# A change to a kernel

A Trainium2 kernel in Tile for eight cores. Each change is traced through the code before it is run; then its result is given, and at the end why.

## The inputs

From the reference program:

~~~python
D_MODEL = 1024
BATCH = 1
SEQ = 256
DEPTH = 2
MEM_LEN = 256
POOL_WIDTH = D_MODEL // 2
POOL_GROUPS = 4
POOL_WINDOWS = (2, 4, 8, 16)
POOL_GROUP_IN = POOL_WIDTH // POOL_GROUPS
POOL_GROUP_OUT = D_MODEL // POOL_GROUPS
CONV_WIDTH = D_MODEL // 2
CONV_KERNEL = 31
IN_COLS = POOL_WIDTH + 2 * CONV_WIDTH + 2 * D_MODEL
N_XHEADS = 4
XHEAD_DIM = D_MODEL // N_XHEADS
D_FF = 2816
N_EXPERTS = 8
TOP_K = 2
N_DENSE = (DEPTH + 1) // 2
N_MOE = DEPTH // 2
EPS = 1e-6
kernel_name = "hybrid_pool_conformer_xattn_moe_trunk"
_drawn_inputs = setup_float32
def setup_float32(seed: int = 0) -> dict:
    key = jax.random.key(0)
    ks = iter(jax.random.split(key, 32))
    f32 = jnp.float32
    def w(shape, fan_in):
        return jax.random.normal(next(ks), shape, f32) * (fan_in ** -0.5)
    def gain(shape):
        return 1.0 + 0.01 * jax.random.normal(next(ks), shape, f32)
    def bias(shape):
        return 0.01 * jax.random.normal(next(ks), shape, f32)
    return {
        "x": jax.random.normal(next(ks), (BATCH, SEQ, D_MODEL), f32),
        "mem": jax.random.normal(next(ks), (BATCH, MEM_LEN, D_MODEL), f32),
        "g_mix": gain((DEPTH, D_MODEL)),
        "w_in": w((DEPTH, D_MODEL, IN_COLS), D_MODEL),
        "w_pool": w((DEPTH, POOL_GROUPS, POOL_GROUP_IN, POOL_GROUP_OUT), POOL_GROUP_IN),
        "pool_scale": 1.0 + 0.02 * jax.random.normal(next(ks), (DEPTH, D_MODEL), f32),
        "w_dw": w((DEPTH, CONV_KERNEL, 1, CONV_WIDTH), CONV_KERNEL),
        "b_dw": bias((DEPTH, CONV_WIDTH)),
        "conv_ln_g": gain((DEPTH, CONV_WIDTH)),
        "conv_ln_b": bias((DEPTH, CONV_WIDTH)),
        "w_conv_out": w((DEPTH, CONV_WIDTH, D_MODEL), CONV_WIDTH),
        "w_mix_out": w((DEPTH, D_MODEL, D_MODEL), D_MODEL),
        "g_xattn": gain((DEPTH, D_MODEL)),
        "g_mem": gain((DEPTH, D_MODEL)),
        "w_xq": w((DEPTH, D_MODEL, D_MODEL), D_MODEL),
        "w_xkv": w((DEPTH, D_MODEL, 2 * D_MODEL), D_MODEL),
        "w_xo": w((DEPTH, D_MODEL, D_MODEL), D_MODEL),
        "g_ffn": gain((DEPTH, D_MODEL)),
        "w_ffn_gu": w((N_DENSE, D_MODEL, 2 * D_FF), D_MODEL),
        "w_ffn_down": w((N_DENSE, D_FF, D_MODEL), D_FF),
        "w_router": w((N_MOE, D_MODEL, N_EXPERTS), D_MODEL),
        "b_router": bias((N_MOE, N_EXPERTS)),
        "w_moe_gu": w((N_MOE, N_EXPERTS, D_MODEL, 2 * D_FF), D_MODEL),
        "w_moe_down": w((N_MOE, N_EXPERTS, D_FF, D_MODEL), D_FF),
        "g_final": gain((D_MODEL,)),
    }
def setup_float32(seed=0):
    import zlib
    import numpy as np
    out = dict(_drawn_inputs(seed))
    spreads = {}
    factors = {'g_mix': 3.067,
     'conv_ln_g': 6.317,
     'conv_ln_b': 4.026,
     'g_xattn': 8.0,
     'g_mem': 8.0,
     'g_final': 185.002,
     'g_ffn': 8.0,
     'b_router': 64.0}
    for name, (base, spread) in spreads.items():
        noise = np.random.default_rng([zlib.crc32(name.encode()), seed]).standard_normal(out[name].shape)
        drawn = base * np.exp(spread * noise) if base else spread * noise
        out[name] = jnp.asarray(drawn.astype(out[name].dtype))
    for name, factor in factors.items():
        out[name] = (out[name] * factor).astype(out[name].dtype)
    return out
def setup_inputs():
    return {k: jnp.asarray(v).astype(jnp.bfloat16) for k, v in setup_float32(0).items()}
~~~

## The kernel

This version passes the check below. Parts that the changes do not touch are left out, as marked.

~~~python
import concourse.bass as bass
import concourse.tile as tile
from concourse import mybir
C8 = ("core_a", "core_b", "hbm")
C4 = ("core_a", "core_b")
BF = mybir.dt.bfloat16
F32 = mybir.dt.float32
FH = mybir.dt.float16
I32 = mybir.dt.int32
ACT = mybir.ActivationFunctionType
ALU = mybir.AluOpType
AX = mybir.AxisListType
GROUPS = [list(range(8))]
EPS = 1e-6
NF = 11
CAP = 128
# ... lines 17 to 37 left out
def kernel(tc, ins, outs):
    nc = tc.nc
    V, S, P, T = nc.vector, nc.scalar, nc.gpsimd, nc.tensor
    dma = nc.sync.dma_start
# ... lines 42 to 44 left out
    half = nc.tensor.partition_id() % 2
    from contextlib import ExitStack
    with ExitStack() as es:
        const = es.enter_context(tc.sbuf_pool(name="const", bufs=1))
        wp = es.enter_context(tc.sbuf_pool(name="wp", bufs=1))
        act = es.enter_context(tc.sbuf_pool(name="act", bufs=1))
        ev2 = es.enter_context(tc.sbuf_pool(name="ev2", bufs=2))
        psp = es.enter_context(tc.psum_pool(name="psp", bufs=6))
        psy = es.enter_context(tc.psum_pool(name="psy", bufs=1))
        def ps(shape, dt=F32):
            n = 1
            for d in shape[1:]:
                n *= d
            t = psp.tile([128, 512 if dt == F32 else 1024], dt, tag="ps", name="ps")
            v = t[0:shape[0], 0:n]
            if len(shape) == 3:
                v = v.rearrange("p (a b) -> p a b", a=shape[1])
# ... lines 62 to 64 left out
        def sb(pool, shape, dt, tag, **kw):
            _n[0] += 1
            if pool is ev2:
                n = 1
                for d in shape[1:]:
                    n *= d
                n *= 4 if dt == F32 else 2
                if n in SHARED:
                    return pool.tile(shape, dt, tag=f"t{n}", bufs=SHARED[n], name=f"{tag}_{_n[0]}")
            return pool.tile(shape, dt, tag=tag, name=f"{tag}_{_n[0]}", **kw)
        queue = []
        def feed(budget, marker=None):
            while queue and budget > 0:
                us, fn = queue.pop(0)
                budget -= us
                d = fn()
                if marker is not None:
                    tc.add_manual_dep(d.ins, marker.ins.name,
                                      mybir.DependencyInfo(mybir.DependencyClass.Sync, mybir.DependencyReason.DATA),
                                      reason="weights behind the exchange")
        def gather(items, budget=0, between=()):
            with tc.collective(replica_groups=GROUPS, shared_outs=[o for o, *_ in items], sems=len(items)) as cc:
                todo = []
                for (o, i, mode, pat), sem in zip(items, cc.sems):
                    inc = cc.remote_dma_broadcast_einops(o, i, remote_sem=sem, **{mode: pat})
                    todo.append((sem, inc, o))
                trig = cc.last_trigger
                for i, (sem, inc, o) in enumerate(todo):
                    cc.wait_inc(sem, inc, acquire=[o])
                    if i < len(between):
                        between[i]()
            feed(budget, trig)
        AG = "R p f -> S p R f"
# ... lines 98 to 148 stand in the diff
                    W[l][key] = big(shape, "w_in")
                elif key in "kvq":
                    W[l][key] = small(shape, "w_" + key)
                else:
                    W[l][key] = sb(wp, shape, BF, "w_" + key)
            return W[l][key]
        def queue_in(l):
            src = ins["w_in"][l].rearrange("(k p) c -> p k c", p=128)
            for a, b, o in ((128, 192, pid * 64 + 512), (192, 256, pid * 64 + 1024), (256, 384, pid * 128 + 1536),
                            (384, 512, pid * 128 + 2560), (0, 128, grp * 128)):
                later((b - a) / 128 * 1.46, lambda a=a, b=b, o=o: dma(new(l, "in", [128, 8, 512])[:, :, a:b], src[:, :, ds(o, b - a)]))
            later(0.2, lambda: dma(new(l, "pool", [128, 128])[:], ins["w_pool"][l, 0]))
        def queue_kv(l):
            src = ins["w_xkv"][l].rearrange("(k p) c -> p k c", p=128)
            for i, key in enumerate("kv"):
                later(1.56, lambda i=i, key=key: dma(new(l, key, [128, 8, 256])[:], src[:, :, ds(grp * 256 + i * 1024, 256)]))
        def queue_out(l):
            for h in range(2):
                later(0.75, lambda h=h: dma(new(l, "pw", [128, 8, 128])[h * 64:h * 64 + 64],
                                            ins["w_conv_out"][l].rearrange("(k p) c -> p k c", p=64)))
            later(1.46, lambda: dma(new(l, "mix", [128, 8, 128])[:], ins["w_mix_out"][l].rearrange("(k p) c -> p k c", p=128)))
        def queue_qo(l):
            later(1.56, lambda: dma(new(l, "q", [128, 8, 256])[:], ins["w_xq"][l].rearrange("(k p) c -> p k c", p=128)))
            later(1.46, lambda: dma(new(l, "o", [128, 8, 128])[:], ins["w_xo"][l].rearrange("(k p) c -> p k c", p=128)))
        FT = [(0, 128), (128, 128), (256, 96)]
        wgu, wdn = [], []
        def ffn_up(j):
            wgu.append(big([128, 8, 352], "wgu"))
            src = ins["w_ffn_gu"][0].rearrange("(k p) c -> p k c", p=128)
            return dma(wgu[j][:], src[:, :, ds(pid * 352 + j * 2816, 352)])
        def ffn_down(j):
            wdn.append(small([128, 2, 1024], "wdn"))
            if j == 0:
                return dma(wdn[0][:], ins["w_ffn_down"][0, 0:256, :].rearrange("(t p) c -> p t c", p=128))
            return dma(wdn[1][0:96, 0, :], ins["w_ffn_down"][0, 256:352, :])
# ... lines 184 to 189 left out
        def moe_dma(i, part):
            if i not in moe_w:
                moe_w[i] = (big([128, 8, 2, 256], "mgu"), small([128, 2, 1024], "mdn"))
            a, b = moe_w[i]
            c0 = (i % NF) * 256
            if part < 2:
                src = ins["w_moe_gu"][0, 0].rearrange("(k p) c -> p k c", p=128)
                return dma(a[:, :, part, :], src[:, :, part * 2816 + c0:part * 2816 + c0 + 256])
            return dma(b[:], ins["w_moe_down"][0, 0, c0:c0 + 256, :].rearrange("(t p) c -> p t c", p=128))
        def queue_moe(i):
# ... lines 200 to 210 stand in the diff
        queue_ffn()
        ones_f = const.tile([128, 128], F32, name="ones_f")
        P.memset(ones_f[:], 1.0)
        ident_f = const.tile([128, 128], F32, name="ident_f")
        P.affine_select(ident_f[:], ones_f[:], [[-1, 128]], ALU.is_equal, 0.0, base=0, channel_multiplier=1)
        ident = const.tile([128, 128], BF, name="ident")
        P.tensor_copy(ident[:], ident_f[:])
        ident_h = const.tile([128, 128], FH, name="ident_h")
        P.tensor_copy(ident_h[:], ident_f[:])
        tri = const.tile([128, 128], BF, name="tri")
        P.affine_select(tri[:], ones_f[:], [[1, 128]], ALU.is_gt, 0.0, base=0, channel_multiplier=-1)
        mhalf = const.tile([128, 2], F32, name="mhalf")
        P.memset(mhalf[:], -0.5)
        ones = const.tile([128, 128], BF, name="ones")
        P.memset(ones[:], 1.0)
        inv1024 = const.tile([8, 1], F32, name="inv1024")
        P.memset(inv1024[:], 1.0 / 1024.0)
        blk512 = const.tile([128, 2, 64], F32, name="blk512")
        P.memset(blk512[:], 0.0)
        for q in range(2):
            P.memset(blk512[q * 64:q * 64 + 64, q, :], 1.0 / 512.0)
        iota_i = const.tile([128, 256], I32, name="iota_i")
# ... lines 233 to 239 stand in the diff
            V.tensor_copy(vt[i][:], p)
        def col(key, i=0, n=1, p=128):
            part, row = R[key]
            return vt[part][0:p, row + i:row + i + n]
        xT = const.tile([128, 256], F32, name="xT")
# ... lines 245 to 248 left out
        turn(0)
# ... lines 250 to 252 left out
        def pair_tiles(p, shape):
            return [sb(act, [p] + shape, BF, "XP", bufs=4) for h in range(2)]
        def warm(n):
            w = psy.tile([128, 512], F32, name="warm", tag="y0")
            for i in range(n):
                T.matmul(w[:, 0:256], ones[:], warm_x[:], start=True, stop=True)
        def send_x(gcol, pair=True, budget=0, filler=None, between=None):
            if pair:
                xg = [sb(ev2, [128, 256], BF, "xg") for h in range(2)]
                XG = pair_tiles(128, [8, 256])
            else:
                xg = [sb(ev2, [128, 256], FH, "xg")]
                XG = [sb(act, [128, 8, 256], FH, "XP", bufs=4)]
            V.tensor_scalar(xg[0][:], xT[:], gcol, None, op0=ALU.mult)
            sq = sb(ev2, [128, 256], F32, "sq32")
            S.activation(sq[:], xT[:], ACT.Square)
            if pair:
                V.scalar_tensor_tensor(xg[1][:], xT[:], gcol, xg[0][:], op0=ALU.mult, op1=ALU.subtract)
            stp = ps([1, 256])
            T.matmul(stp, ones_f[:, 0:1], sq[:], start=True, stop=True)
            st = sb(ev2, [1, 256], F32, "st")
            V.tensor_copy(st[:], stp)
            ST = sb(ev2, [8, 256], F32, "ST")
            items = [(XG[0][:], xg[0][:], "repeat", AG), (ST[:], st[:], "repeat", "R p f -> S (R p) f")]
            if pair:
                items.append((XG[1][:], xg[1][:], "repeat", AG))
            if filler:
                filler()
            gather(items, budget, [(lambda f=f: f(XG, ST)) for f in between or ()])
            return XG, ST
        def mm_pair(out, w, X, x=lambda X, k: X[:, k, :], hs=(0, 1), ks=range(8)):
            for h in hs:
                for k in ks:
                    T.matmul(out, w(k), x(X[h], k), start=k == 0 and h == 0, stop=k == 7 and h == 1)
        def rsqrt(o, v):
            p, n = v.shape
            V.tensor_scalar(o, v, EPS, None, op0=ALU.add)
            P.tensor_tensor(o, o, mhalf[0:p, 0:n], op=ALU.pow)
        HALVES = [slice(0, 128), slice(128, 256)]
        def rstd_cols(ST, own=False):
            n = 1 if own else 2
            p = ps([128, n])
            for i, s in enumerate(HALVES):
                if own:
                    T.matmul(p, ST[:, s], inv_half[0:8, i:i + 1], start=i == 0, stop=i == 1)
                else:
                    T.matmul(p[:, i:i + 1], ST[:, s], inv1024[0:8, 0:1], start=True, stop=True)
# ... lines 300 to 307 left out
        def rows_bc(dgs):
            o = ps([128, 256])
            T.matmul(o, ones_f[:], dgs[:].rearrange("p t f -> p (t f)"), start=True, stop=True)
            rbc = sb(ev2, [128, 256], F32, "rbc")
# ... lines 312 to 323 stand in the diff
            for k in range(8):
                T.transpose(mp[:, k, :], mn[:, k * 128:(k + 1) * 128], ident_f[0:32, 0:32])
            mt = const.tile([128, 8, 32], F32, name="mt")
            V.tensor_copy(mt[:], mp)
            out = []
            for l in range(2):
                m32 = sb(ev2, [128, 8, 32], F32, "m32")
                V.tensor_tensor(m32[:], mt[:], col("g_mem", l * 8, 8).unsqueeze(2).broadcast_to([128, 8, 32]), op=ALU.mult)
                m = [const.tile([128, 8, 32], FH, name=f"m{l}{h}") for h in range(2)]
                split(m[0][:], m[1][:], m32[:])
                out.append(m)
            return out
        def gather_mem(m, l, budget):
            f = lambda a: a.rearrange("p k t -> p (k t)")
            gather([(MG[l][h][:].rearrange("p r k t -> p r (k t)"), f(m[l][h][:]), "repeat", AG) for h in range(2)], budget)
        KT = [const.tile([128, 2, 2, 256], BF, name=f"KT{l}") for l in range(2)]
        VV = [const.tile([128, 2, 256], FH, name=f"VV{l}") for l in range(2)]
        def keys(l, d):
            p = ps([128, 256])
            mm_pair(p, lambda k: W[l]["k"][:, k, d * 128:(d + 1) * 128], MG[l], lambda X, k: X[:, :, k, :])
            return lambda: split(KT[l][:, d, 0], KT[l][:, d, 1], p)
        def values(l, m):
            p = ps([128, 256])
            for k in range(8):
                T.matmul(p, C["mv"][:, k, m * 128:(m + 1) * 128], W[l]["v"][:, k, :], start=k == 0, stop=k == 7)
            S.copy(VV[l][:, m, :], p)
        diag = []
        C = {}
        def make_diag(l):
            dg = const.tile([128, 16, 128], BF, name=f"diag{l}")
            wd = const.tile([128, 32], F32, name=f"wd{l}")
            V.tensor_scalar(wd[:], col(f"dw{l}", 0, 32), 0.5, None, op0=ALU.mult)
            for q in range(2):
                V.tensor_tensor(dg[:, :, q * 64:q * 64 + 64], id2[:].unsqueeze(1).broadcast_to([128, 16, 64]),
# ... lines 358 to 372 stand in the diff
                V.tensor_scalar(lt[:], dif_f[:], win[:, st:st + 1], None, op0=ALU.is_lt)
# ... lines 374 to 380 stand in the diff
            gcols = lambda j: lambda k: W[l]["in"][:, k, 256 + j * 128:384 + j * 128]
# ... lines 382 to 391 stand in the diff
            if extra:
                extra()
            mm_pair(w["ab"], abw, XG, hs=(1,))
            ab, rtok = w["ab"], w["rtok"]
            rbc = rows_bc(w["dgs"])
            mm_pair(gp[0], gcols(0), XG, hs=(1,))
            a_s = sb(ev2, [64, 256], F32, "a_s")
            b_s = sb(ev2, [64, 256], F32, "b_s")
            V.tensor_tensor(b_s[:], ab[64:128, :], rbc[64:128, :], op=ALU.mult)
            S.activation(b_s[:], b_s[:], ACT.Tanh, scale=0.5)
            V.tensor_tensor(a_s[:], ab[0:64, :], rbc[0:64, :], op=ALU.mult)
# ... lines 403 to 406 left out
            V.scalar_tensor_tensor(u32[:], b_s[:], 1.0, a_s[:], op0=ALU.add, op1=ALU.mult)
            V.tensor_copy(U[0][0:64, 30:286], u32[:])
            S.copy(U[0][64:128, 29:285], u32[:])
# ... lines 410 to 412 left out
            mm_pair(gp[1], gcols(1), XG, hs=(0,))
# ... lines 414 to 417 left out
                             start=h == 0 and j == 0, stop=h == 1 and j == 15)
            gates = [sb(act, [128, 256], F32, f"gate{j}") for j in range(2)]
            V.tensor_tensor(gates[0][:], gp[0], rbc[:], op=ALU.mult)
            S.activation(gates[0][:], gates[0][:], ACT.Tanh, scale=0.5)
# ... lines 422 to 431 stand in the diff
                for t, h, k in ups[a:b]:
                    T.matmul(up[:, t, :], XG[h][:, k, t * 128:(t + 1) * 128], W[l]["in"][:, k, 0:128],
                             start=k == 0 and h == 0, stop=k == 7 and h == 1)
            us = sb(ev2, [128, 2, 2, 128], BF, "us")
            def us_lo(t):
                V.scalar_tensor_tensor(us[:, 1, t, :], up[:, t, :], rtok[:, t:t + 1], us[:, 0, t, :],
# ... lines 438 to 440 left out
            V.tensor_reduce(sr[:], CV[:].rearrange("p r m -> p m r"), axis=AX.X, op=ALU.add)
# ... lines 442 to 444 left out
            V.tensor_tensor(xc[:], CV[:], mu.unsqueeze(1).broadcast_to([128, 8, 16]), op=ALU.subtract)
            up_mm(6, 16)
            xs = sb(ev2, [128, 8, 16], F32, "xs")
            S.activation(xs[:], xc[:], ACT.Square)
            S.mul(us[:, 0, 0, :], up[:, 0, :], rtok[:, 0:1])
            bc = lambda key: col(key, l * 8, 8).unsqueeze(2).broadcast_to([128, 8, 16])
            V.tensor_tensor(xc[:], xc[:], bc("ln_g"), op=ALU.mult)
# ... lines 452 to 458 left out
            S.mul(us[:, 0, 1, :], up[:, 1, :], rtok[:, 1:2])
            rcb = sb(ev2, [16, 2, 64], F32, "rcb")
            V.tensor_copy(rcb[:], rc[:].unsqueeze(2).broadcast_to([16, 2, 64]))
            rs = ps([128, 16])
            T.matmul(rs, rcb[:].rearrange("p a b -> p (a b)"), ident_f[0:16, 0:16], start=True, stop=True)
            V.tensor_tensor(xc[:], xc[:], rs.unsqueeze(1).broadcast_to([128, 8, 16]), op=ALU.mult)
            V.tensor_tensor(xc[:], xc[:], bc("ln_b"), op=ALU.add)
            th = sb(ev2, [128, 8, 16], F32, "th")
            S.activation(th[:], xc[:], ACT.Tanh, scale=0.5)
            us_lo(1)
            v32 = sb(ev2, [128, 128], F32, "v32")
            V.scalar_tensor_tensor(v32[:].rearrange("p (k t) -> p k t", k=8), th[:], 1.0, xc[:], op0=ALU.add, op1=ALU.mult)
# ... lines 471 to 477 stand in the diff
                for t in range(2):
                    T.matmul(pp, us[:, h, t, :], C["band"][:, t, :], start=h == 0 and t == 0, stop=h == 1 and t == 1)
            if l == 1:
                k0 = keys(l, 0)
            pl = sb(ev2, [128, 2, 256], BF, "pl")
            pl32 = sb(ev2, [128, 256], F32, "pl32")
            V.tensor_tensor(pl32[:], pp, C["icnt"][:], op=ALU.mult)
# ... lines 485 to 489 left out
            S.mul(ys[:], yp, ps_scale[:, l:l + 1])
            zp = sb(act, [128, 256], F32, "zp")
            V.scalar_tensor_tensor(zp[:], gates[0][:], 1.0, ys[:], op0=ALU.add, op1=ALU.mult)
            k0()
            VG = [sb(act, [128, 8, 8, 16], BF, f"VG{h}") for h in range(2)]
            yc = [ps([128, 128]) for q in range(2)]
            def pw(h):
# ... lines 497 to 503 stand in the diff
            for q in range(2):
                V.scalar_tensor_tensor(par(z1)[:, q, :], par(gates[1])[:, q, :], 1.0, yc[q], op0=ALU.add, op1=ALU.mult)
            z = [sb(ev2, [128, 256], BF, "z") for h in range(2)]
            V.scalar_tensor_tensor(z[0][:], z1[:], 0.25, zp[:], op0=ALU.mult, op1=ALU.add)
            z32 = sb(ev2, [128, 256], F32, "z32")
            V.scalar_tensor_tensor(z32[:], z1[:], 0.25, zp[:], op0=ALU.mult, op1=ALU.add)
            V.tensor_tensor(z[1][:], z32[:], z[0][:], op=ALU.subtract)
            mv = sb(act, [128, 8, 256], FH, "mv")
            S.copy(mv[:].rearrange("p k (r t) -> p k r t", r=8), MG[l][0][:].rearrange("p r k t -> p k r t"))
            C["mv"] = mv
            k1 = keys(l, 1)
            k1()
# ... lines 516 to 524 stand in the diff
                    mm_pair(w["qp"][d], lambda k: W[l]["q"][:, k, d * 128:(d + 1) * 128], XG,
# ... lines 526 to 540 stand in the diff
            V.tensor_scalar(sm[:, 0:1], rt[:, 0:1], 0.0625, None, op0=ALU.mult)
            qs = sb(ev2, [128, 2, 2, 128], BF, "qs")
            for d in range(2):
                S.copy(qs[:, 0, d, :], qp[d])
                V.tensor_tensor(qs[:, 1, d, :], qp[d], qs[:, 0, d, :], op=ALU.subtract)
            sp = ps([128, 256])
# ... lines 547 to 553 stand in the diff
            S.activation(pe[:], sp, ACT.Exp, bias=sm[:, 2:3], scale=sm[:, 0:1], accum_out=sm[:, 3:4])
            V.reciprocal(sm[:, 3:4], sm[:, 3:4])
            pb = sb(ev2, [128, 256], FH, "pb")
            V.tensor_scalar(pb[:], pe[:], sm[:, 3:4], None, op0=ALU.mult)
# ... lines 558 to 563 left out
            for d in range(2):
                for m in range(2):
                    T.matmul(op[:, d, :], VV[l][:, m, d * 128:(d + 1) * 128], pts[:, m, :], start=m == 0, stop=m == 1)
            os_ = sb(ev2, [128, 2, 128], FH, "os")
# ... lines 568 to 574 stand in the diff
                    i = h * 2 + d
                    T.matmul(xd, W[l]["o"][:, i, :], OG[:, 2 * h:2 * h + 2, d, :], start=i == 0, stop=i == 7)
            V.tensor_tensor(xT[:], xT[:], xd, op=ALU.add)
        def reduce_features(Y, budget=0):
            YR = sb(ev2, [128, 8, 256], Y.dtype, "AG")
            gather([(YR[:], Y[:], "rearrange", "R p S f -> S p R f")], budget)
# ... lines 581 to 583 left out
            V.tensor_tensor(xT[:], xT[:], p, op=ALU.add)
        def ffn():
            w = {}
            def up(XG, t, j):
                f0, fn = FT[t]
                p = ps([fn, 256])
# ... lines 590 to 604 stand in the diff
                if t < 2:
                    nxt = up(XG, t + 1, 0)
                if t == 0:
                    rbc = rows_bc(w["dgs"])
                gs = sb(ev2, [128, 256], F32, "f_g")
                V.tensor_tensor(gs[0:fn], g, rbc[0:fn], op=ALU.mult)
                th = sb(ev2, [128, 256], F32, "f_t")
# ... lines 612 to 619 stand in the diff
                for t, (f0, fn) in enumerate(FT):
                    for f in range(4):
                        T.matmul(py[f], wdn[t // 2][0:fn, t % 2, (f4 + f) * 128:(f4 + f + 1) * 128], hT[0:fn, t, :],
                                 start=t == 0, stop=t == 2)
                for f in range(4):
                    if f % 2:
                        S.mul(Y[:, f4 + f, :], py[f], 32.0)
                    else:
                        V.tensor_scalar(Y[:, f4 + f, :], py[f], 32.0, None, op0=ALU.mult)
            warm(8)
            reduce_features(Y)
        def moe():
            xg = sb(ev2, [128, 256], F32, "xg32")
            V.tensor_scalar(xg[:], xT[:], col("g_ffn", 1), None, op0=ALU.mult)
# ... lines 634 to 636 left out
            S.activation(sq[:], xT[:], ACT.Square)
            wr = sb(act, [128, 8], F32, "wr")
            V.tensor_copy(wr[:], wr_b[:])
            br = sb(act, [128, 8], F32, "br")
            V.tensor_copy(br[:], br_b[:])
# ... lines 642 to 652 left out
            XK = sb(ev2, [128, 8, 2, 128], BF, "XG")
# ... lines 654 to 701 left out
            def selection(s):
# ... lines 703 to 715 left out
                wT = sb(act, [128, 256], BF, "wT")
# ... lines 717 to 721 left out
            def experts(s, weights):
                hg, wT = selection(s)
                yp = [psy.tile([128, 512], F32, name="y", tag=f"y{j}") for j in range(2)]
                for i in range(NF):
                    a, b = weights(i)
                    for f in range(2):
                        g = ps([128, CAP])
                        for k in range(8):
                            T.matmul(g, a[:, k, 0, f * 128:(f + 1) * 128], hg[:, k, :], start=k == 0, stop=k == 7)
                        u = ps([128, CAP])
                        for k in range(8):
                            T.matmul(u, a[:, k, 1, f * 128:(f + 1) * 128], hg[:, k, :], start=k == 0, stop=k == 7)
                        th = sb(ev2, [128, CAP], F32, "m_t")
                        S.activation(th[:], g, ACT.Tanh, scale=0.5)
                        V.scalar_tensor_tensor(th[:], th[:], 1.0, g, op0=ALU.add, op1=ALU.mult)
                        h = sb(ev2, [128, CAP], BF, "m_h")
                        V.tensor_tensor(h[:], th[:], u, op=ALU.mult)
                        for j in range(2):
                            T.matmul(yp[j][:], h[:], b[:, f, j * 512:(j + 1) * 512],
                                     start=i == 0 and f == 0, stop=i == NF - 1 and f == 1)
                y = sb(act, [128, 1024], BF, "ymoe")
                S.mul(y[:, 0:512], yp[0][:], 0.5)
                V.tensor_scalar(y[:, 512:1024], yp[1][:], 0.5, None, op0=ALU.mult)
                return y, wT
            def streamed(base, ahead):
                def weights(i):
                    for n in range(i, min(i + ahead, NF)):
                        if base + n not in moe_w:
                            for part in range(3):
                                moe_dma(base + n, part)
                    return moe_w[base + i]
                return weights
            feed(100)
            cnt = nc.values_load(cnt_i[0:1, 0:1], min_val=0, max_val=256)
            y, wT = experts(0, streamed(0, 7))
            Y = sb(act, [128, 8, 256], BF, "Y")
            for f in range(8):
                p = ps([128, 256])
# ... lines 760 to 766 stand in the diff
                    V.tensor_tensor(Y[:, f, :], Y[:, f, :], p, op=ALU.add)
            reduce_features(Y)
        def final():
            xg = sb(ev2, [128, 256], BF, "xg")
            V.tensor_scalar(xg[:], xT[:], col("g_final"), None, op0=ALU.mult)
            sq = sb(ev2, [128, 256], F32, "sq32")
            S.activation(sq[:], xT[:], ACT.Square)
# ... lines 774 to 784 left out
            XK = sb(ev2, [128, 8, 2, 128], BF, "XG")
            gather([(LS[:], ls[:], "repeat", "R p f -> S p R f"),
                    (XK[:].rearrange("p r t c -> p r (t c)"), xts[:].rearrange("p t c -> p (t c)"), "repeat", "R p f -> S p R f")])
            rt = sb(act, [128, 2], F32, "rt3")
            V.tensor_reduce(rt[:], LS[:].rearrange("p r f -> p f r"), axis=AX.X, op=ALU.add)
            V.tensor_scalar(rt[:], rt[:], 1.0 / 1024, EPS, op0=ALU.mult, op1=ALU.add)
            P.tensor_tensor(rt[:], rt[:], mhalf[:], op=ALU.pow)
            o = sb(act, [128, 2, 8, 128], BF, "Y")
            V.tensor_scalar(o[:, 0], XK[:, :, 0, :], rt[:, 0:1], None, op0=ALU.mult)
            S.mul(o[:, 1], XK[:, :, 1, :], rt[:, 1:2])
            dst = outs[0][0].rearrange("(t p) c -> p t c", p=128)
            for t in range(2):
                dma(dst[:, t, :], o[:, t].rearrange("p r c -> p (r c)"))
        warm_x = const.tile([128, 256], BF, name="warm_x")
        P.memset(warm_x[:], 1.0)
        iota_f = const.tile([128, 256], F32, name="iota_f")
        pid_f = const.tile([128, 1], F32, name="pid_f")
        onehot = const.tile([128, 8], F32, name="onehot")
        inv_half = const.tile([8, 2], F32, name="inv_half")
        win = const.tile([128, 5], F32, name="win")
        ps_scale = const.tile([128, 2], F32, name="ps_scale")
        id2 = const.tile([128, 64], F32, name="id2")
        def constants():
# ... lines 808 to 811 left out
            V.tensor_reduce(win[:, 0:1], win[:, 2:5], axis=AX.X, op=ALU.add)
            V.tensor_scalar(win[:, 0:1], win[:, 0:1], 2.0, None, op0=ALU.add)
            V.tensor_scalar(win[:, 1:2], win[:, 0:1], 128.0, None, op0=ALU.add)
# ... lines 815 to 817 left out
            V.tensor_reduce(inv_half[:], oh, axis=AX.X, op=ALU.add)
            V.tensor_scalar(inv_half[:], inv_half[:], 1.0 / 1024.0, None, op0=ALU.mult)
            V.tensor_tensor(id2[:], ident_f[:, 0:64], ident_f[:, 64:128], op=ALU.add)
            turn(1)
# ... lines 822 to 845 stand in the diff
~~~

## The check

Each version is built for the chip and then run in the instruction-level simulator with its race detector on. The run must end, and the outputs must be finite and agree with the reference within bounds. A version can fail by a data race, a semaphore race, a deadlock, NaN or inf, wrong values, a read of memory that it has not written, or a refusal by the build. The simulator fills memory that was never written with NaN and refuses most reads of bytes that still belong to an earlier tile. Tile gives a tile its slot at its first write; tiles of one tag take their slots in the order in which the code first writes them, while other ready work may be reordered; a deadlock over slots is found when the kernel is built.

## Change 1, to the kernel above

~~~diff
--- before.py
+++ after.py
@@ -98,51 +98,57 @@
         one = const.tile([128, 1], F32, name="one")
         V.memset(one[:], 0.0)
         S.activation(one[:], one[:], ACT.Tanh)
-        vecs = [const.tile([128, 128], BF, name=f"vec{i}") for i in range(2)]
+        vecs = [const.tile([128, 128], BF, name=f"vec{i}") for i in range(3)]
         R = {}
-        rows = [0, 0]
+        rows = [0, 0, 0]
         def vrow(part, key, ap, n, w=128, eng=None):
             row = rows[part]
             o = vecs[part][row:row + n, 0:w]
             if w == 64:
                 o = vecs[part][row:row + n, :].rearrange("p (s c) -> p s c", s=2)
                 ap = ap.unsqueeze(1).broadcast_to([n, 2, 64])
-            (eng or nc.scalar.dma_start)(o, ap)
+            (eng or dma)(o, ap)
             R[key] = (part, row)
             rows[part] += n
         xtok = const.tile([128, 2, 128], BF, name="xtok")
         dma(xtok[:], ins["x"][0].rearrange("(t p) c -> p t c", p=128))
         for v in vecs:
             V.memset(v[:], 0.0)
-        vrow(0, "g_mix", ins["g_mix"][:, :], 2)
-        vrow(0, "g_mem", ins["g_mem"][:, :].rearrange("l (k c) -> (l k) c", c=128), 16, eng=dma)
+        vrow(0, "g_mem", ins["g_mem"][:, :].rearrange("l (k c) -> (l k) c", c=128), 16, eng=nc.scalar.dma_start)
         memt = const.tile([32, 1024], BF, name="memt")
         nc.scalar.dma_start(memt[:], ins["mem"][0])
+        vrow(0, "g_mix", ins["g_mix"][:, :], 2)
         pid_i = const.tile([128, 1], I32, name="pid_i")
         dma(pid_i[:], nc.partition_id_tensor[0:1, 0:1].bitcast(I32).broadcast_to([128, 1]))
-        for l in range(2):
-            R[f"dw{l}"] = (1, rows[1])
-            row = rows[1]
-            v = vecs[1]
-            nc.scalar.dma_start(v[row:row + 15, :], ins["w_dw"][l, 0:30, 0, :].rearrange("(j s) c -> j (s c)", s=2))
-            nc.scalar.dma_start(v[row + 15:row + 16, 0:64], ins["w_dw"][l, 30:31, 0, :])
-            nc.scalar.dma_start(v[row + 16:row + 17, 64:128], ins["w_dw"][l, 0:1, 0, :])
-            nc.scalar.dma_start(v[row + 17:row + 32, :], ins["w_dw"][l, 1:31, 0, :].rearrange("(j s) c -> j (s c)", s=2))
-            rows[1] += 32
-        vrow(1, "g_xattn", ins["g_xattn"][:, :], 2)
-        vrow(1, "g_ffn", ins["g_ffn"][:, :], 2)
-        vrow(1, "g_final", ins["g_final"][:].rearrange("(a c) -> a c", a=1), 1)
-        vrow(1, "pool_scale", ins["pool_scale"][:, :], 2)
-        vrow(1, "b_dw", ins["b_dw"][:, :], 2, 64)
-        vrow(1, "ln_g", ins["conv_ln_g"][:, :].rearrange("l (k c) -> (l k) c", c=64), 16, 64)
-        vrow(1, "ln_b", ins["conv_ln_b"][:, :].rearrange("l (k c) -> (l k) c", c=64), 16, 64)
+        def taps(l, part):
+            row = rows[part]
+            R[f"dw{l}"] = (part, row)
+            v = vecs[part]
+            dma(v[row:row + 15, :], ins["w_dw"][l, 0:30, 0, :].rearrange("(j s) c -> j (s c)", s=2))
+            dma(v[row + 15:row + 16, 0:64], ins["w_dw"][l, 30:31, 0, :])
+            dma(v[row + 16:row + 17, 64:128], ins["w_dw"][l, 0:1, 0, :])
+            dma(v[row + 17:row + 32, :], ins["w_dw"][l, 1:31, 0, :].rearrange("(j s) c -> j (s c)", s=2))
+            rows[part] += 32
+        def vectors():
+            taps(0, 1)
+            vrow(1, "b_dw", ins["b_dw"][:, :], 2, 64)
+            vrow(1, "ln_g", ins["conv_ln_g"][:, :].rearrange("l (k c) -> (l k) c", c=64), 16, 64)
+            vrow(1, "ln_b", ins["conv_ln_b"][:, :].rearrange("l (k c) -> (l k) c", c=64), 16, 64)
+            vrow(1, "pool_scale", ins["pool_scale"][:, :], 2)
+            vrow(1, "g_xattn", ins["g_xattn"][:, :], 2)
+        def vectors_late():
+            taps(1, 2)
+            vrow(2, "g_ffn", ins["g_ffn"][:, :], 2)
+            vrow(2, "g_final", ins["g_final"][:].rearrange("(a c) -> a c", a=1), 1)
+            dma(wr_b[:], ins["w_router"][0])
+            dma(br_b[:], ins["b_router"][0:1, :].broadcast_to([128, 8]))
         W = [{}, {}]
         def later(us, fn):
             queue.append((us, fn))
         def big(shape, name):
             return wp.tile(shape, BF, tag="mgu", bufs=7, name=name)
         def small(shape, name):
-            return wp.tile(shape, BF, tag="mdn", bufs=8, name=name)
+            return wp.tile(shape, BF, tag="mdn", bufs=7, name=name)
         def new(l, key, shape):
             if key not in W[l]:
                 if key == "in":
@@ -200,11 +206,10 @@
             for part in range(3):
                 later(1.6, lambda part=part: moe_dma(i, part))
         wr_b = const.tile([128, 8], BF, name="wr_b")
-        nc.scalar.dma_start(wr_b[:], ins["w_router"][0])
         br_b = const.tile([128, 8], BF, name="br_b")
-        nc.scalar.dma_start(br_b[:], ins["b_router"][0:1, :].broadcast_to([128, 8]))
         queue_in(0)
-        feed(100)
+        feed(1.4)
+        vectors()
         queue_kv(0)
         queue_out(0)
         queue_qo(0)
@@ -233,7 +238,7 @@
         P.iota(iota_i[:], [[1, 256]], base=0, channel_multiplier=0)
         dif_i = const.tile([128, 256], I32, name="dif_i")
         P.iota(dif_i[:], [[1, 256]], base=0, channel_multiplier=-1)
-        vt = [const.tile([128, 128], F32, name=f"vt{i}") for i in range(2)]
+        vt = [const.tile([128, 128], F32, name=f"vt{i}") for i in range(3)]
         def turn(i):
             p = ps([128, 128], BF)
             T.transpose(p, vecs[i][:], ident[:])
@@ -312,12 +317,14 @@
             V.tensor_copy(rbc[:], o)
             return rbc
         MG = [[const.tile([128, 8, 8, 32], FH, name=f"MG{l}{h}") for h in range(2)] for l in range(2)]
-        def prep_mem():
+        def stat_mem():
             msq = sb(act, [32, 1024], F32, "Y")
             mss = const.tile([32, 2], F32, name="mss")
             S.activation(msq[:], memt[:], ACT.Square, accum_out=mss[:, 0:1])
             V.tensor_scalar(mss[:, 1:2], mss[:, 0:1], 1.0 / 1024, EPS, op0=ALU.mult, op1=ALU.add)
             P.tensor_tensor(mss[:, 1:2], mss[:, 1:2], mhalf[0:32, 0:1], op=ALU.pow)
+            return mss
+        def prep_mem(mss):
             mn = sb(ev2, [32, 1024], F32, "mn")
             V.tensor_scalar(mn[:], memt[:], mss[:, 1:2], None, op0=ALU.mult)
             mp = ps([128, 8, 32])
@@ -358,15 +365,16 @@
                                 wd[:, q * 16:q * 16 + 16].unsqueeze(2).broadcast_to([128, 16, 64]), op=ALU.mult)
             diag.append(dg)
         def make_band():
-            dif_f = sb(ev2, [128, 256], F32, "dif_f")
+            dif_f = const.tile([128, 256], F32, name="dif_f")
             V.tensor_copy(dif_f[:], dif_i[:])
-            cnt = sb(ev2, [128, 256], F32, "cnt")
+            cnt = const.tile([128, 256], F32, name="cnt")
             V.tensor_scalar(cnt[:], iota_f[:], 1.0, win[:, 0:1], op0=ALU.add, op1=ALU.min)
             icnt = const.tile([128, 256], F32, name="icnt")
             V.reciprocal(icnt[:, 0:16], cnt[:, 0:16])
             V.tensor_copy(icnt[:, 16:256], icnt[:, 15:16].broadcast_to([128, 240]))
             band = const.tile([128, 2, 256], BF, name="band")
-            for st in range(2):
+            C["icnt"], C["band"] = icnt, band
+            def half(st):
                 lt = sb(ev2, [128, 256], F32, "lt")
                 eq = sb(ev2, [128, 256], F32, "eq")
                 o = 128.0 * st
@@ -374,7 +382,8 @@
                 V.scalar_tensor_tensor(lt[:], dif_f[:], o, lt[:], op0=ALU.is_ge, op1=ALU.mult)
                 V.scalar_tensor_tensor(eq[:], dif_f[:], o, cnt[:], op0=ALU.is_equal, op1=ALU.mult)
                 V.tensor_tensor(band[:, st, :], lt[:], eq[:], op=ALU.subtract)
-            C["icnt"], C["band"] = icnt, band
+            half(0)
+            C["half"] = half
         def mixer(l, budget, filler=None, extra=None):
             w = {}
             gp = {}
@@ -382,10 +391,11 @@
             abw = lambda k: W[l]["in"][:, k, 128:256]
             def on_hi(XG, ST):
                 w["ab"] = ps([128, 256])
-                mm_pair(w["ab"], abw, XG, hs=(0,))
+                mm_pair(w["ab"], abw, XG, hs=(0,), ks=range(4))
             def on_st(XG, ST):
                 w["rtok"] = rstd_cols(ST)
                 w["dgs"] = rows_diag(w["rtok"])
+                mm_pair(w["ab"], abw, XG, hs=(0,), ks=range(4, 8))
                 gp[0] = ps([128, 256])
                 mm_pair(gp[0], gcols(0), XG, hs=(0,))
             XG, ST = send_x(col("g_mix", l), budget=budget, filler=filler or (lambda: warm(10)), between=[on_hi, on_st])
@@ -422,10 +432,12 @@
             cs = sb(ev2, [128, 128], F32, "cs")
             V.tensor_scalar(cs[:], cp, col("b_dw", l), None, op0=ALU.add)
             CV = sb(ev2, [128, 8, 16], F32, "CV")
-            gather([(CV[:], cs[:].rearrange("p (s f) -> p s f", s=8), "rearrange", "R p S f -> S p R f")], 7)
+            gather([(CV[:], cs[:].rearrange("p (s f) -> p s f", s=8), "rearrange", "R p S f -> S p R f")], 6.2 if l == 0 else 4.8)
             mm_pair(gp[1], gcols(1), XG, hs=(1,))
             V.tensor_tensor(gates[1][:], gp[1], rbc[:], op=ALU.mult)
             S.activation(gates[1][:], gates[1][:], ACT.Tanh, scale=0.5)
+            if l == 0:
+                make_band()
             up = ps([128, 2, 128])
             ups = [(t, h, k) for t in range(2) for h in range(2) for k in range(8)]
             def up_mm(a, b):
@@ -471,7 +483,7 @@
             vs = [sb(ev2, [128, 128], BF, f"vs{h}") for h in range(2)]
             split(vs[0][:], vs[1][:], v32[:])
             if l == 0:
-                make_band()
+                C["half"](1)
                 k0 = keys(l, 0)
             pp = ps([128, 256])
             for h in range(2):
@@ -497,7 +509,7 @@
                 for q in range(2):
                     p = slice(q * 64, q * 64 + 64)
                     mm_pair(yc[q], lambda k: W[l]["pw"][p, k, :], VG, lambda X, k: X[p, :, k, :], hs=(h,))
-            gather([(VG[h][:].rearrange("p r k t -> p r (k t)"), vs[h][:], "repeat", AG) for h in range(2)], 2,
+            gather([(VG[h][:].rearrange("p r k t -> p r (k t)"), vs[h][:], "repeat", AG) for h in range(2)], 3 if l == 0 else 0,
                    [lambda: pw(0), lambda: pw(1)])
             z1 = sb(ev2, [128, 256], F32, "z1")
             par = lambda a: a[:].rearrange("p (m s) -> p s m", s=2)
@@ -516,9 +528,9 @@
             ZG = pair_tiles(128, [8, 256])
             xd = ps([128, 256])
             mix = lambda h: mm_pair(xd, lambda k: W[l]["mix"][:, k, :], ZG, hs=(h,))
-            gather([(ZG[h][:], z[h][:], "repeat", AG) for h in range(2)], 2, [lambda: mix(0), lambda: mix(1)])
+            gather([(ZG[h][:], z[h][:], "repeat", AG) for h in range(2)], 3 if l == 0 else 0, [lambda: mix(0), lambda: mix(1)])
             V.tensor_tensor(xT[:], xT[:], xd, op=ALU.add)
-        def attention(l, extra=None):
+        def attention(l, extra=None, after=None):
             w = {}
             def q_mm(XG, h):
                 for d in range(2):
@@ -526,15 +538,16 @@
                             lambda X, k: X[:, k, ds(half * 128, 128)], hs=(h,))
             def on_hi(XG, ST):
                 w["qp"] = [ps([128, 128]) for d in range(2)]
-                q_mm(XG, 0)
             def on_st(XG, ST):
                 w["rt"] = rstd_cols(ST, own=True)
+                q_mm(XG, 0)
             def filler():
                 values(l, 0)
-                values(l, 1)
                 if extra:
                     extra()
-            XG, ST = send_x(col("g_xattn", l), budget=6, filler=filler, between=[on_hi, on_st])
+            XG, ST = send_x(col("g_xattn", l), budget=3 if l == 0 else 4.8, filler=filler, between=[on_hi, on_st])
+            if after:
+                after()
             q_mm(XG, 1)
             qp, rt = w["qp"], w["rt"]
             sm = sb(ev2, [128, 4], F32, "sm")
@@ -547,7 +560,8 @@
             todo = [(d, a, b) for a, b in ((0, 0), (0, 1), (1, 0)) for d in range(2)]
             for i, (d, a, b) in enumerate(todo):
                 T.matmul(sp, qs[:, a, d, :], KT[l][:, d, b, :], start=i == 0, stop=i == 5)
-            warm(8)
+            values(l, 1)
+            warm(2)
             V.tensor_reduce(sm[:, 1:2], sp, axis=AX.X, op=ALU.max)
             V.tensor_scalar(sm[:, 2:3], sm[:, 1:2], sm[:, 0:1], -1.0, op0=ALU.mult, op1=ALU.mult)
             pe = sb(ev2, [128, 256], F32, "pe")
@@ -568,7 +582,7 @@
             V.tensor_copy(os_[:], op)
             warm(8)
             OG = sb(ev2, [128, 8, 2, 128], FH, "AG")
-            gather([(OG[:].rearrange("p r d t -> p r (d t)"), os_[:].rearrange("p d t -> p (d t)"), "repeat", AG)], 1.5)
+            gather([(OG[:].rearrange("p r d t -> p r (d t)"), os_[:].rearrange("p d t -> p (d t)"), "repeat", AG)], 1.5 if l == 0 else 0)
             xd = ps([128, 256])
             for h in range(4):
                 for d in range(2):
@@ -590,15 +604,17 @@
                 for k in range(8):
                     T.matmul(p, wgu[j][:, k, f0:f0 + fn], XG[0][:, k, :], start=k == 0, stop=k == 7)
                 return p
-            def on_hi(XG, ST):
-                w["g"] = up(XG, 0, 0)
             def on_st(XG, ST):
                 w["rtok"] = rstd_cols(ST)
                 w["dgs"] = rows_diag(w["rtok"])
-            XG, ST = send_x(col("g_ffn", 0), pair=False, budget=8, filler=lambda: warm(10), between=[on_hi, on_st])
+                w["g"] = up(XG, 0, 0)
+            XG, ST = send_x(col("g_ffn", 0), pair=False, budget=8, filler=lambda: warm(8), between=[lambda *a: None, on_st])
             hT = sb(act, [128, 3, 256], FH, "hT")
             rbc = None
             nxt = None
+            fin = []
+            def close(t, fn, th, us):
+                V.scalar_tensor_tensor(hT[0:fn, t, :], th[0:fn], 1.0, us[0:fn], op0=ALU.add, op1=ALU.mult)
             for t, (f0, fn) in enumerate(FT):
                 g = w["g"] if t == 0 else nxt
                 u = up(XG, t, 1)
@@ -612,8 +628,11 @@
                 S.activation(th[0:fn], gs[0:fn], ACT.Tanh, scale=0.5)
                 us = sb(ev2, [128, 256], F32, "f_u")
                 V.scalar_tensor_tensor(us[0:fn], u, 1 / 64.0, rbc[0:fn], op0=ALU.mult, op1=ALU.mult)
-                V.scalar_tensor_tensor(th[0:fn], th[0:fn], 1.0, gs[0:fn], op0=ALU.add, op1=ALU.mult)
-                V.tensor_tensor(hT[0:fn, t, :], th[0:fn], us[0:fn], op=ALU.mult)
+                P.tensor_tensor(us[0:fn], us[0:fn], gs[0:fn], op=ALU.mult)
+                fin.append((t, fn, th, us))
+                if t:
+                    close(*fin[t - 1])
+            close(*fin[2])
             Y = sb(act, [128, 8, 256], FH, "Y")
             for f4 in (0, 4):
                 py = [ps([128, 256]) for f in range(4)]
@@ -760,7 +779,7 @@
                 T.matmul(p, y[:, f * 128:(f + 1) * 128], wT[:], start=True, stop=True)
                 (S.copy if f % 2 else V.tensor_copy)(Y[:, f, :], p)
             with tc.If(cnt > CAP):
-                y, wT = experts(1, streamed(NF, 6))
+                y, wT = experts(1, streamed(NF, 5))
                 for f in range(8):
                     p = ps([128, 256])
                     T.matmul(p, y[:, f * 128:(f + 1) * 128], wT[:], start=True, stop=True)
@@ -822,24 +841,29 @@
             V.tensor_scalar(ps_scale[:], col("pool_scale", 0, 2), 0.5, None, op0=ALU.mult)
         mem_parts = []
         def start():
-            mem_parts.append(prep_mem())
+            warm(10)
+            mem_parts.append(prep_mem(mss))
             constants()
             make_diag(0)
+        def late_constants():
+            turn(2)
+            make_diag(1)
         def spread_mem():
             gather_mem(mem_parts[0], 0, 0)
-            gather_mem(mem_parts[0], 1, 6.2)
         ET = mybir.EngineType
         with tc.manual_schedule(engines={ET.PE, ET.DVE, ET.Activation}):
-            mixer(0, 0, start, spread_mem)
+            mss = stat_mem()
+            mixer(0, 4.3, start, spread_mem)
             queue_in(1)
-            attention(0, lambda: make_diag(1))
+            vectors_late()
+            attention(0, late_constants, lambda: gather_mem(mem_parts[0], 1, 0))
             queue_kv(1)
             queue_out(1)
             queue_qo(1)
             ffn()
             for i in range(7):
                 queue_moe(i)
-            mixer(1, 5)
+            mixer(1, 3)
             attention(1)
         moe()
         final()
~~~

### Trace

1. Hunks in order.
- Setup: `vecs`, `rows`, `vt` grow from two to three. Most `vrow` loads move to the `dma` queue. `taps`, `vectors`, `vectors_late` are new. Tag "mdn" goes from 8 to 7 slots.
- Queue: `feed(100)` after `queue_in(0)` becomes `feed(1.4)`, followed by `vectors()`.
- `prep_mem` is split into `stat_mem` and `prep_mem(mss)`. `make_band` is split into two halves, with `dif_f` and `cnt` in `const`.
- `mixer`: the `ab` product is split at k=4, and the gather budgets change.
- `attention`: `q_mm` and `values(l, 1)` move, `after` is new, budgets change.
- `ffn`: `on_hi` is dropped, and a `P.tensor_tensor` and `close` are new.
- `experts(1, ...)` streams 5 ahead instead of 6. The main sequence passes 4.3 and 3, and calls `vectors_late`, `late_constants` and the second `gather_mem`.

2. Vectors. Part 0 rows: g_mem 0..15, g_mix 16..17. Part 1: taps 32, b_dw 2, ln_g 16, ln_b 16, pool_scale 2, g_xattn 2, in all 70 of 128. Part 2: taps 32, g_ffn 2, g_final 1, in all 35. All three tiles are zeroed by `for v in vecs: V.memset(v[:], 0.0)` before any load. Is part 2 transposed before use? `late_constants` runs `turn(2)` and then `make_diag(1)`, after `vectors_late()`. The readers `col("g_ffn", 0)` in `ffn` and `col("g_final")` in `final` come later. `wr_b` and `br_b` are loaded in `vectors_late`, before `moe` copies them. These reads all have an earlier writer.

3. Weight feed at the start. `queue_in(0)` queues, in order, columns 128:192 (0.73), 192:256 (0.73), 256:384 (1.46), 384:512 (1.46), 0:128 (1.46) and pool (0.2). `while queue and budget > 0` with 1.4 pops 128:192, leaving 0.67, then 192:256, leaving -0.06, and stops. So only columns 128:256 of `W[0]["in"]` have a traced DMA. Before, 100 emptied the queue here.

4. When is the next feed? After this, `vectors()` only issues vector loads, and `queue_kv`, `queue_out`, `queue_qo` and `queue_ffn` are queueing calls. `stat_mem` has no feed. `mixer(0, 4.3, start, spread_mem)` calls `send_x`, whose filler `start` runs `warm`, `prep_mem`, `constants` and `make_diag`; the printed lines hold no feed, and some lines of `constants` are left out. Then comes `gather(items, budget, ...)`.

5. Order inside `gather`: `cc.wait_inc(sem, inc, acquire=[o])` and `between[i]()` run in the loop inside the `with`. `feed(budget, trig)` stands after the `with` block. Items for `pair=True` are XG[0], ST, XG[1].
- i=0: `on_hi` reads `abw(k)`, columns 128:256, k=0..3. These are loaded.
- i=1: `on_st` runs `rstd_cols`, `rows_diag`, `ab` for k=4..7 (loaded), then `mm_pair(gp[0], gcols(0), XG, hs=(0,))`.
- i=2: no callback is left.
- Then `feed(4.3, trig)` pops 256:384 (2.84 left), 384:512 (1.38 left), 0:128 (-0.08) and stops.

6. What does `gcols(0)` read? `W[l]["in"][:, k, 256 + j * 128:384 + j * 128]` with j=0 is columns 256:384. For l=0 that is exactly the third queue item, which is popped after `on_st` has been traced. Could a dependency still put the load first? Tile records dependencies in the order of the trace: here the matmul comes first as a reader and the DMA second as a writer, so the edge found is write-after-read, and the DMA waits for the eight matmuls. The manual dependency in `feed` only puts the DMA behind the trigger. Nothing makes the PE wait for the load, and the PE keeps its traced order under `manual_schedule`.

7. Does the region hold anything else? The tile is the first of tag "mgu" traced, from `new(l, "in", [128, 8, 512])`, and it has a slot because of the first two DMAs. Columns 256:512 and 0:128 of it are unwritten when `on_st` runs. All eight matmuls k=0..7 take columns 256:384 of these as the stationary operand. They add into `gp[0]`, and the later `mm_pair(gp[0], gcols(0), XG, hs=(1,))` accumulates on top, its h=1 products using loaded weights. `gates[0]` comes from `gp[0]`, so NaN would spread to `zp`, `z` and `xT`. A hidden feed among the left-out lines would be the only rescue; none is visible, and none is needed by the passing code, where 100 emptied the queue.

8. The other layer 0 weights. Columns 384:512 are first read by `gcols(1)` after the send_x feed, and 0:128 in `up_mm`, after it too. The conv gather's 6.2 pops pool (6.0), k (4.44), v (2.88), two pw (1.38), mix (-0.08). `keys(0, 0)` and `pw` follow. The VG gather's 3 pops q (1.44) and o (-0.02), both before `attention`. Those readers have writers; `on_st` is the exception.

9. Layer 1. `queue_in(1)` is queued before `attention(0)`, behind what is left of the ffn items, whose queueing lines are left out, so the exact pops there cannot be counted. Tag "mdn" with 7 slots: k0, v0, q0, wdn0, wdn1, k1, v1 fill it, and q1 takes k0's slot after `keys(0, 1)`, long past. No cycle shows in that order.

10. Remaining places. `P.tensor_tensor(us, us, gs)` has SBUF operands only; the Trainium skill says GpSimd cannot access PSUM, and none is used. `close` reads `th` and `us` one trip late, with `hT` complete after `close(*fin[2])`. `ab` split at k=4 keeps one start (h=0, k=0) and one stop (h=1, k=7), in its own `ps` tile. The band's second half is written by `C["half"](1)` before `pp` reads `C["band"]`.

11. Weighing. Step 6 holds on every schedule: the first mixer's gate product reads 256 KiB of weight columns before their load is traced, and the load then waits for the read. It is ordered, so it is not a race. It comes first in the run, before any layer 1 question. The forecast is a read of never-written memory, with NaN as its consequence if the read itself is let through.

Verdict before the run: it reads memory that it has not written, or goes out of bounds (chance of passing: 5 in 100).

### Result

The version read memory that it had not written, or went out of bounds.

~~~text
concourse.bass_interp.WorkerFailure: Worker process crashed during simulation: 1 (exit code 1), 2 (exit code 1), 3 (exit code 1), 4 (exit code 1), 5 (exit code 1), 6 (exit code 1), 7 (exit code 1), 8 (exit code 1)
Worker 1 raised RuntimeError: Attempt to read data for sbuf tensor w_in_135 (id: 15) accessed memory that's uninitialized
(The other workers' errors are in this exception's `raised`, and on stderr.)
~~~

## Trying a fix

Steps 5 and 6 found this fault: all eight workers stopped, and worker 1's message names `w_in_135`. `on_st` reads columns 256:384 through `gcols(0)` before any load. The repair must trace that third `queue_in(0)` item before `mixer(0, 4.3, start, spread_mem)`; a second small feed keeps `vectors()` early.

~~~diff
--- before.py
+++ after.py
@@ -211,4 +211,5 @@
         feed(1.4)
         vectors()
+        feed(1.4)
         queue_kv(0)
         queue_out(0)
~~~

The second `feed(1.4)` pops exactly columns 256:384 (1.46), so `on_st` reads loaded bytes; `feed(4.3)` then pops 384:512, 0:128, pool and k. Starting one item further on with the same budgets leaves no later feed behind its former place, so no other weight becomes late. The slots of "mgu" and "mdn" keep their order. What remains is a fault in layer 1 or in left-out lines that this one hid. Chance of passing: 84 in 100.

The patched version passed the check.

The run confirms that with columns 256:384 loaded before `on_st` the whole program passes; it was not run on a chip. This cures the fault. It gives up that load's place behind the exchange's trigger, since no marker is passed to the added `feed(1.4)`. "before `mixer(0, 4.3, start, spread_mem)`" asks too much: the load need only be traced before the product in `on_st`, so a feed in `gather` ahead of the callbacks is another place.

## Why change 1 failed

Tile takes dependencies in trace order, so a load traced after its reader waits for that reader instead of feeding it. The rule applies here because `gather` runs `between[i]()` inside the `with` block and calls `feed(budget, trig)` only after it. Before the change, `feed(100)` had emptied the queue of `queue_in(0)`'s items ahead of every callback.

A chip would be harmed: it would multiply whatever bytes SBUF held, since by the code nothing makes TensorE wait for that load.

The trace in hindsight. Step 6 decides the case and holds. Recounted for the failing version and standing: 1.4 less two times 0.73 is -0.06; 4.3 leaves 2.84, 1.38, -0.08; 6.2 leaves 6.0, 4.44, 2.88, 1.38, -0.08. In the patched version the queue starts one item further on, so 4.3 leaves 2.84, 1.38, 1.18, -0.38. Step 11's "256 KiB" is right: 128 partitions by 8 by 128 bf16 values. Step 9's slot order rested partly on left-out queueing lines; the passing run shows no fault there. The result settles the doubt in step 7 about a hidden feed: none supplied the columns.

To carry over. When a change shortens a weight feed, recount the queue at each later reader, whether it stands in a callback or not, and check that every slice it reads already has its load traced, since Tile orders by trace.
